# A change to a kernel

A Trainium2 kernel in raw Bass. Each change is traced through the code before it is run; then its result is given, and at the end why.

## The inputs

From the reference program:

~~~python
D_MODEL = 1024
BATCH = 1
SEQ = 512
DEPTH = 2
GRID_W = 64
CTX_LEN = 256
ROPE_THETA = 10000.0
RMS_EPS = 1e-6
GLA_HEADS = 4
GLA_DK = 64
GLA_DV = 128
GLA_RANK = 16
GLA_TAU = 16.0
GLA_CHUNK = 64
SWA_HEADS = 8
SWA_KV_HEADS = 2
SWA_HD = 64
WINDOW = 128
SWA_BLOCK = WINDOW
MLA_HEADS = 8
MLA_Q_RANK = 512
MLA_KV_RANK = 256
MLA_NOPE = 128
MLA_ROPE = 64
MLA_V = 128
MLA_BLOCK = 128
MLA_SCALE = (MLA_NOPE + MLA_ROPE) ** -0.5
N_EXPERTS = 64
TOP_K = 8
N_GROUPS = 8
TOPK_GROUPS = 4
D_EXPERT = 256
D_SHARED = 256
ROUTED_SCALE = 2.5
MOE_BLOCK = 128
EVEN_SPLITS = (GLA_HEADS * GLA_DK, GLA_HEADS * GLA_DK, GLA_HEADS * GLA_DV, GLA_HEADS * GLA_DV, GLA_RANK, GLA_RANK, SWA_HEADS * SWA_HD, SWA_KV_HEADS * SWA_HD, SWA_KV_HEADS * SWA_HD)
EVEN_IN = sum(EVEN_SPLITS)
EVEN_OUT = GLA_HEADS * GLA_DV + SWA_HEADS * SWA_HD
ODD_SPLITS = (MLA_Q_RANK, MLA_KV_RANK, MLA_ROPE)
ODD_IN = sum(ODD_SPLITS)
ODD_OUT = MLA_HEADS * MLA_V
N_EVEN = (DEPTH + 1) // 2
N_ODD = DEPTH // 2
~~~

The reference program's inputs, by name, type and shape:

~~~text
x: float32 [1, 512, 1024]
c: float32 [1, 1024]
ctx: float32 [1, 256, 1024]
c_ctx: float32 [1024]
w_mod: float32 [2, 1024, 6144]
b_mod: float32 [2, 6144]
g_mix_pre: float32 [2, 1024]
g_mix_post: float32 [2, 1024]
g_ffn_pre: float32 [2, 1024]
g_ffn_post: float32 [2, 1024]
w_in_e: float32 [1, 1024, 2336]
gla_wa2: float32 [1, 2, 16, 256]
gla_ba: float32 [1, 2, 256]
gla_norm: float32 [1, 128]
swa_sink: float32 [1, 8]
w_out_e: float32 [1, 1024, 1024]
w_in_o: float32 [1, 1024, 832]
mla_q_norm: float32 [1, 512]
mla_kv_norm: float32 [1, 256]
w_uq: float32 [1, 512, 1536]
w_ukv: float32 [1, 256, 2048]
w_out_o: float32 [1, 1024, 1024]
w_router: float32 [2, 1024, 64]
b_router: float32 [2, 64]
w_exp_gate: float32 [2, 64, 1024, 256]
w_exp_up: float32 [2, 64, 1024, 256]
w_exp_down: float32 [2, 64, 256, 1024]
w_sh_gate: float32 [2, 1024, 256]
w_sh_up: float32 [2, 1024, 256]
w_sh_down: float32 [2, 256, 1024]
~~~

## The kernel

This version passes the check below. Parts that the changes do not touch are left out, as marked.

~~~python
from contextlib import ExitStack
import numpy as np
import concourse.bass as bass
from concourse import mybir
F32 = mybir.dt.float32
I32 = mybir.dt.int32
ALU = mybir.AluOpType
ACT = mybir.ActivationFunctionType
AX = mybir.AxisListType.X
P = 128
D = 1024
KD = D // P
NCTX, NLAT = 256, 512
T = NCTX + NLAT
NT = T // P
CT = NCTX // P
DEPTH = 2
EPS = 1e-6
GH, GDK, GDV, GRANK, GTAU = 4, 64, 128, 16, 16.0
SH, SKV, SHD, WIN = 8, 2, 64, 128
MH, MQR, MKR, MN, MR, MV = 8, 512, 256, 128, 64, 128
# ... lines 22 to 97 left out
def load_mod_columns(sp, tr, layer, js, m, bcol, gcol, loaded):
    dr = tr.dram
    for s in range(2):
        for i, j in enumerate(js):
            if layer and s and j >= 2:
                continue
            sp.dma_start(m[:, s, i, :], tr.mod_raw[layer, s, j * D:(j + 1) * D].rearrange("(p k) -> p k", k=KD)) \
                .then_inc(loaded, 16)
    sp.dma_start(bcol[:], dr["b_mod"][layer, js[0] * D:(js[-1] + 1) * D].rearrange("(j p k) -> p j k", j=len(js), k=KD)) \
        .then_inc(loaded, 16)
    for i, n in enumerate(("g_mix_pre", "g_mix_post", "g_ffn_pre", "g_ffn_post")):
        sp.dma_start(gcol[:, i, :], dr[n][layer].rearrange("(p k) -> p k", k=KD)).then_inc(loaded, 16)
def start(tr):
    nc, dr = tr.nc, tr.dram
    halves, top = (slice(0, KD // 2), slice(KD // 2, KD)), (slice(0, 2), slice(SUB, SUB + 2))
    with Phase(nc) as ph:
# ... lines 114 to 121 left out
        squared, rooted = ph.sem("squared"), ph.sem("rooted")
        c_loaded, w_loaded = ph.sem("c_loaded"), [[ph.sem(f"w_loaded{i}{j}") for j in range(2)] for i in range(2)]
        silu_done, mod_done, rows_done = ph.sem("silu_done"), ph.sem("mod_done"), ph.sem("rows_done")
        turns_done, loaded, biased, ident_loaded = ph.sem("turns_done"), ph.sem("columns_loaded"), ph.sem("biased"), ph.sem("ident_loaded")
        with ph.block() as block:
            @block.sync
            def _(sp):
                sp.dma_start(c2[:, 0, :], dr["c"].rearrange("o (p k) -> (o p) k", k=KD)).then_inc(c_loaded, 16)
                sp.dma_start(c2[:, 1, :], dr["c_ctx"].rearrange("(p k) -> p k", k=KD)).then_inc(c_loaded, 16)
                w_dram = dr["w_mod"][0].rearrange("(p k) n -> p k n", k=KD)
                for i in range(2):
                    for j in range(2):
                        sp.dma_start(w[i][:, halves[j], :], w_dram[:, halves[j], i * D:(i + 1) * D]).then_inc(w_loaded[i][j], 16)
                for t in range(NT):
                    src = dr["ctx"][0, t * P:(t + 1) * P, :] if t < CT else dr["x"][0, (t - CT) * P:(t - CT + 1) * P, :]
                    sp.dma_start(tr.h[:, t, :], src).then_inc(h_loaded[t], 16)
            @block.scalar
            def _(act):
                act.dma_start(tr.ident[:], dr["c_ident"]).then_inc(ident_loaded, 16)
                act.dma_start(bcol[:], dr["b_mod"][0, 0:2 * D].rearrange("(j p k) -> p j k", j=2, k=KD)).then_inc(loaded, 16)
                act.dma_start(gcol[:, 0, :], dr["g_mix_pre"][0].rearrange("(p k) -> p k", k=KD)).then_inc(loaded, 16)
                act.wait_ge(c_loaded, 32)
                nc.scalar.activation(tr.silu_c[:].rearrange("p k s -> p s k"), c2[:], ACT.Silu).then_inc(silu_done, 1)
                for t in range(NT):
                    act.wait_ge(h_loaded[t], 16)
                    if t:
                        act.wait_ge(squared, t)
                    nc.scalar.activation(sq[:], tr.h[:, t, :], ACT.Square, accum_out=tr.h_ss[:, t:t + 1]) \
                        .then_inc(squared, 1)
                act.wait_ge(squared, NT)
                act.wait_ge(filled, 1)
                nc.scalar.activation(rt[:], tr.h_ss[:], ACT.Sqrt, bias=tr.eps[:, 0:1], scale=1.0 / D).then_inc(rooted, 1)
# ... lines 154 to 175 left out
            def _(dve):
                nc.vector.memset(tr.eps[:], EPS).then_inc(filled, 1)
                nc.vector.memset(tr.ones[:], 1.0)
                nc.vector.memset(tr.slot_row[:, :, MAXBLK:MAXBLK + 8], QUADS * T)
                nc.vector.memset(tr.blocks[:], 0)
                for i in range(2):
                    dve.wait_ge(mod_done, i + 1)
                    for b in range(2):
                        nc.vector.tensor_copy(rows[top[b], i, :], acc[i][b][top[b], :]).then_inc(rows_done, 1)
                dve.wait_ge(loaded, 32)
                dve.wait_ge(turns_done, 2)
                pre_columns(dve, tr, 0, m, bcol, gcol, biased, turned[:].rearrange("p j k s -> p s j k"))
                dve.wait_ge(rooted, 1)
                nc.vector.reciprocal(tr.h_rs[:], rt[:])
def pre_columns(dve, tr, layer, m, bcol, gcol, biased, raw=None):
# ... lines 191 to 199 left out
class ModulationEnd:
    def __init__(self, tr, ph):
        self.tr, self.nc = tr, tr.nc
# ... lines 203 to 206 left out
        self.loaded = [ph.sem(f"mod_loaded{i}") for i in range(DEPTH)]
        self.biased, self.pre_biased = ph.sem("mod_biased"), ph.sem("mod_pre_biased")
        self.rows_done, self.stored = ph.sem("mod_rows_done"), ph.sem("mod_rows_stored")
    def sync(self, sp):
        load_mod_columns(sp, self.tr, 0, (2, 3, 4, 5), self.m[0], self.bcol[0], self.gcol[0], self.loaded[0])
        load_mod_columns(sp, self.tr, 1, (0, 1, 2, 3, 4, 5), self.m[1], self.bcol[1], self.gcol[1], self.loaded[1])
# ... lines 213 to 221 left out
    def vector(self, dve):
        n = 0
        for layer in range(DEPTH):
            at = 2 * layer
            dve.wait_ge(self.loaded[layer], 16 * 13)
# ... lines 227 to 241 left out
def norm_transpose(tr, layer, uT, load_ahead):
    nc = tr.nc
    with Phase(nc) as ph:
        xn = [ph.sb(f"xn{i}", [P, D]) for i in range(2)]
        pt = [ph.ps(f"pt{i}", [P, 4, P]) for i in range(4)]
        scaled, turned, placed = ph.sem("scaled"), ph.sem("turned"), ph.sem("placed")
        placed_v = ph.sem("placed_v")
        with ph.block() as block:
            @block.sync
            def _(sp):
                load_ahead(sp)
            @block.scalar
            def _(act):
                for t in range(NT):
                    s = 1 if t < CT else 0
                    act.wait_ge(turned, 2 * t + 2)
                    for k in range(4, 8):
                        nc.scalar.activation(uT[:, k, t * P:(t + 1) * P], pt[(2 * t + 1) % 4][:, k - 4, :],
                                             ACT.Identity, bias=tr.pre_shift[:, layer, k, s:s + 1],
                                             scale=tr.pre_scale[:, layer, k, s:s + 1]).then_inc(placed, 1)
            @block.vector
            def _(dve):
                def scale(t):
                    if t >= 2:
                        dve.wait_ge(turned, 2 * (t - 1))
                    nc.vector.tensor_scalar(xn[t % 2][:], tr.h[:, t, :], tr.h_rs[:, t:t + 1], None, ALU.mult) \
                        .then_inc(scaled, 1)
                scale(0)
                for t in range(NT):
                    if t + 1 < NT:
                        scale(t + 1)
                    s = 1 if t < CT else 0
                    dve.wait_ge(turned, 2 * t + 1)
                    for k in range(4):
                        nc.vector.tensor_scalar(uT[:, k, t * P:(t + 1) * P], pt[(2 * t) % 4][:, k, :],
                                                tr.pre_scale[:, layer, k, s:s + 1], tr.pre_shift[:, layer, k, s:s + 1],
                                                ALU.mult, ALU.add).then_inc(placed_v, 1)
            @block.tensor
            def _(pe):
                for t in range(NT):
                    pe.wait_ge(scaled, t + 1)
                    for half in range(2):
                        if t >= 2:
                            pe.wait_ge(placed if half else placed_v, 4 * (t - 1))
                        for k in range(4):
                            mm = nc.tensor.transpose(pt[(2 * t + half) % 4][:, k, :],
                                                     xn[t % 2][:, half * 4 + k:D:KD], tr.ident[:])
                        mm.then_inc(turned, 1)
# ... lines 290 to 329 left out
        bank = [ph.ps(f"bank{i}", [P, 512]) for i in range(NB)]
# ... lines 331 to 355 left out
            def _(sp):
                for m, (i, s) in enumerate(items):
                    layer, n = slices[i]
                    sp.wait_ge(copied, m + 1)
                    sp.dma_start(tr.mod_raw[layer, s:s + 1, n * MC:(n + 1) * MC],
                                 rows[m % 2 * SUB:m % 2 * SUB + 1, m // 2 % ROWS, :]).then_inc(stored[m // 2 % ROWS], 16)
                for q in range(ROWS):
                    sp.wait_ge(stored[q], 16 * sum(m // 2 % ROWS == q for m in range(len(items))))
            @block.gpsimd
            def _(pool):
                for i, (layer, n) in enumerate(slices):
                    if i >= MBUF:
                        pool.wait_ge(part_done, last_item[i - MBUF])
                    pool.dma_start(wm[i % MBUF], dr["w_mod"][layer].rearrange("(p k) n -> p k n", k=KD)
                                   [:, :, n * MC:(n + 1) * MC]).then_inc(wm_loaded[i % MBUF], 16)
# ... lines 371 to 453 left out
ORDER = [list(range(NT)), list(range(CT))[::-1] + list(range(CT, NT))[::-1]]
# ... lines 455 to 467 left out
            def _(sp):
                load_ahead(sp)
            @block.gpsimd
            def _(pool):
                for i in range(2):
                    other = slice((1 - i) * GDK, (2 - i) * GDK)
                    nc.gpsimd.memset(qb[other, :, :, i, :], 0.0)
                    nc.gpsimd.memset(sm[other, :, :, i, :], 0.0)
# ... lines 476 to 496 left out
            def _(act):
                for n, c in enumerate(chunks):
                    act.wait_ge(turned, n + 1)
                    nc.scalar.copy(kbt[:, c, :, :], turn[n % 2][:]).then_inc(placed, 1)
                for s in range(NT - 1):
                    for d in range(2):
                        act.wait_ge(state, 2 * s + d + 1)
                        for i in range(2):
                            r = slice(i * GDK, (i + 1) * GDK)
                            m = nc.scalar.copy(sm[r, ORDER[d][s + 1], 2 * d:2 * d + 2, i, :], states[r, s % 2, d])
                        m.then_inc(spread, 1)
# ... lines 508 to 528 left out
def gla_outputs(tr, spare, qa, qb, kb, v, sm, gs, cat):
    nc, dr = tr.nc, tr.dram
    with Phase(nc) as ph:
# ... lines 532 to 537 left out
        ss, rt, rs = ph.sb("ss", [P, NT, GH]), ph.sb("rt", [P, NT, GH]), ph.sb("rs", [P, NT, GH])
        sc = [[ph.ps(f"sc{i}{d}", [P, GH, P]) for d in range(2)] for i in range(2)]
        op = [[ph.ps(f"o{i}{j}", [P, GH, GDV]) for j in range(2)] for i in range(2)]
        loaded, scored, masked = ph.sem("loaded"), ph.sem("scored"), ph.sem("masked")
        joined, state_done, out_added = ph.sem("joined"), ph.sem("state_done"), ph.sem("out_added")
        out_done, out_read, squared = ph.sem("out_done"), ph.sem("out_read"), ph.sem("squared")
# ... lines 544 to 546 left out
        with ph.block() as block:
            @block.sync
            def _(sp):
                sp.dma_start(mask[:], dr["c_causal"]).then_inc(loaded, 16)
                sp.dma_start(norm[:], dr["gla_norm"].to_broadcast([P, GDV])).then_inc(loaded, 16)
                modulation.sync(sp)
# ... lines 553 to 588 left out
            def _(dve):
                dve.wait_ge(loaded, 32)
# ... lines 591 to 600 left out
                def finish(c):
                    o = cat[:, c, 0:GH * GDV]
                    dve.wait_ge(rooted, c + 1)
                    nc.vector.reciprocal(rs[:, c, :], rt[:, c, :]).then_inc(inverted, 1)
                    dve.wait_ge(inverted, c + 1)
                    by_head = o.rearrange("p (h e) -> p h e", h=GH)
                    nc.vector.tensor_tensor(by_head, by_head, rs[:, c, :].unsqueeze(2).to_broadcast([P, GH, GDV]), ALU.mult) \
# ... lines 608 to 625 left out
            def _(act):
                def square(c):
                    act.wait_ge(out_added, c + 1)
                    if c:
                        act.wait_ge(squared, c)
                    for head in range(GH):
                        mm = nc.scalar.activation(sq[:, head, :], cat[:, c, head * GDV:(head + 1) * GDV], ACT.Square,
                                                  accum_out=ss[:, c, head:head + 1])
                    mm.then_inc(squared, 1)
                    act.wait_ge(squared, c + 1)
                    nc.scalar.activation(rt[:, c, :], ss[:, c, :], ACT.Sqrt, bias=tr.eps[:, 0:1], scale=1.0 / GDV).then_inc(rooted, 1)
                for c in range(NT):
                    act.wait_ge(state_done, c + 1)
                    nc.scalar.copy(cat[:, c, 0:GH * GDV].rearrange("p (h e) -> p h e", h=GH), op[c % 2][0][:]) \
                        .then_inc(out_read, 1)
                    if c:
                        square(c - 1)
                square(NT - 1)
            @block.gpsimd
            def _(pool):
                pool.wait_ge(loaded, 32)
                for c in range(NT):
                    g = gs[:, c, :].rearrange("p (h e) -> p h e", h=GH)
                    nc.gpsimd.tensor_tensor(g, g, norm[:].unsqueeze(1).to_broadcast([P, GH, GDV]), ALU.mult) \
                        .then_inc(gated, 1)
def local_attention(tr, sqT, skT, sv, cat, qkT, aT, qa, kb, carry):
# ... lines 652 to 656 left out
    def keys(t):
        if t < CT:
            return list(range(CT)), 0
        near = [j for j in (t - 1, t, t + 1) if CT <= j < NT]
        return list(range(CT)) + near, (1 if t == CT else 0)
    with Phase(nc) as ph:
        s = [ph.sb(f"s{i}", [P, SH, NK]) for i in range(2)]
        pT = ph.sb("pT", [P, CT + 3, SH, P])
# ... lines 665 to 676 left out
        reset = pT[:, CT + 2].rearrange("p h n -> p (h n)")[:, 0:T]
# ... lines 678 to 689 left out
        loaded, scored, masked = ph.sem("loaded"), ph.sem("scored"), ph.sem("masked")
# ... lines 691 to 703 left out
        with ph.block() as block:
            @block.sync
            def _(sp):
                sp.dma_start(mask[:], dr["c_band"]).then_inc(loaded, 16)
                sp.dma_start(sink[:], dr["swa_sink"].to_broadcast([P, SH])).then_inc(loaded, 16)
                sp.dma_start(swap[:], dr["c_swap"]).then_inc(rope_loaded, 16)
                sp.dma_start(rope, dr["c_rope"]).then_inc(rope_loaded, 16)
                sp.wait_ge(cleared, 1)
                for d in range(2):
                    sp.dma_start(wa[d * GRANK:(d + 1) * GRANK, d, :], dr["gla_wa2"][0, d]).then_inc(wa_loaded, 16)
                    sp.dma_start(ba[:, 2 * d:2 * d + 2], dr["gla_ba"][0, d].rearrange("(j p) -> p j", p=P),
                                 allow_slow_non_contiguous=True) \
                        .then_inc(wa_loaded, 16)
            @block.gpsimd
            def _(pool):
                pool.wait_ge(rope_loaded, 32)
                for n, x in enumerate(rotating):
                    pool.wait_ge(swapped, n + 1)
                    nc.gpsimd.tensor_tensor(x, x, rope[:, 0, :], ALU.mult).then_inc(cosines, 1)
                for x in range(4):
                    pool.wait_ge(factor_k, x + 1)
                    nc.gpsimd.tensor_tensor(kb[:, x, :], kb[:, x, :], qkT[:, 2 + x % 2, :], ALU.mult)
            @block.tensor
            def _(pe):
                def score(t, head):
                    near = keys(t)[0][CT:]
# ... lines 730 to 735 left out
                    if t == CT and head == 0:
# ... lines 737 to 809 left out
            def _(dve):
# ... lines 811 to 814 left out
                dve.wait_ge(loaded, 32)
# ... lines 816 to 870 left out
                def decays_between(t, i):
                    if 1 <= t < CT + 1 and i in (2, 5):
# ... lines 873 to 1032 left out
def router_weights(tr):
    return tr.slot_row[:, :, 0:2 * NE].bitcast(F32)
def mix_out(tr, layer, cat, vT, tiles, w, w_loaded, router_loaded):
    nc = tr.nc
    n_t = len(tiles)
    kinds = [0, 1] if tiles[0] < CT else [0]
    with Phase(nc) as ph:
        ph.adopt([w_loaded])
        mb = ph.sb("mod_b", [P, 3, len(kinds), D])
        cT = [ph.sb(f"cT{i}", [P, KD, P]) for i in range(2)]
        tmp = [ph.sb(f"tmp{i}", [P, D]) for i in range(2)]
        row = [ph.sb(f"row{i}", [P, D]) for i in range(2)]
        sq = ph.sb("sq", [P, D])
        ss, rt, rs = ph.sb("ss", [P, 2, n_t]), ph.sb("rt", [P, 2, n_t]), ph.sb("rs", [P, 2, n_t])
        cb = [ph.ps(f"cb{i}", [P, 4, P]) for i in range(2)]
        yb = [ph.ps(f"yb{i}", [P, D]) for i in range(2)]
        vb = [ph.ps(f"vb{i}", [P, 4, P]) for i in range(2)]
        loaded = ph.sem("vectors_loaded")
        cat_turned, cat_v, cat_a = ph.sem("cat_turned"), ph.sem("cat_placed_v"), ph.sem("cat_placed_a")
        y_done, squared, rooted, inverted = ph.sem("y_done"), ph.sem("squared"), ph.sem("rooted"), ph.sem("inverted")
        y_scaled, h_done, scaled, row_done = ph.sem("y_scaled"), ph.sem("h_done"), ph.sem("scaled"), ph.sem("row_done")
        row_stored = [ph.sem(f"row_stored{i}") for i in range(2)]
        v_turned, v_v, v_a = ph.sem("v_turned"), ph.sem("v_placed_v"), ph.sem("v_placed_a")
        with ph.block() as block:
            @block.sync
            def _(sp):
                sp.dma_start(router_weights(tr), tr.dram["w_router"][layer].rearrange("(p q k) e -> p q (k e)", q=QUADS, k=2)) \
                    .then_inc(router_loaded, 16)
                for i in range(3):
                    for s in kinds:
                        sp.dma_start(mb[:, i, s, :], mod_vector(tr, layer, i, s)).then_inc(loaded, 16)
                for n, t in enumerate(tiles):
                    sp.wait_ge(row_done, n + 1)
                    sp.dma_start(tr.rows_x[t * P:(t + 1) * P, :], row[n % 2][:]).then_inc(row_stored[n % 2], 16)
                sp.wait_ge(row_stored[0], 16 * ((n_t + 1) // 2))
                sp.wait_ge(row_stored[1], 16 * (n_t // 2))
            @block.tensor
            def _(pe):
                def turn_cat(n):
                    for half in range(2):
                        if n:
                            pe.wait_ge(cat_a if half else cat_v, n)
                        for k in range(4):
                            mm = nc.tensor.transpose(cb[half][:, k, :], cat[:, tiles[n], half * 4 + k:D:KD], tr.ident[:])
                        mm.then_inc(cat_turned, 1)
                def turn_v(n):
                    pe.wait_ge(row_done, n + 1)
                    for half in range(2):
                        if n:
                            pe.wait_ge(v_a if half else v_v, n)
                        for k in range(4):
                            mm = nc.tensor.transpose(vb[half][:, k, :], row[n % 2][:, half * 4 + k:D:KD], tr.ident[:])
                        mm.then_inc(v_turned, 1)
                turn_cat(0)
                pe.wait_ge(w_loaded, 16)
                for n in range(n_t):
                    if n + 1 < n_t:
                        turn_cat(n + 1)
                    pe.wait_ge(cat_v, n + 1)
# ... lines 1092 to 1097 stand in the diff
                                                  w[:, k, half * 512:(half + 1) * 512],
                                                  start=(k == 0), stop=(k == KD - 1))
                    mm.then_inc(y_done, 1)
                    if n:
                        turn_v(n - 1)
                turn_v(n_t - 1)
            @block.scalar
            def _(act):
                def place_cat(n):
                    act.wait_ge(cat_turned, 2 * n + 2)
                    if n >= 2:
                        act.wait_ge(y_done, n - 1)
                    nc.scalar.copy(cT[n % 2][:, 4:8, :], cb[1][:]).then_inc(cat_a, 1)
                def root(n, which, src):
                    if 2 * n + which:
                        act.wait_ge(squared, 2 * n + which)
                    nc.scalar.activation(sq[:], src, ACT.Square, accum_out=ss[:, which, n:n + 1]).then_inc(squared, 1)
                    act.wait_ge(squared, 2 * n + which + 1)
                    nc.scalar.activation(rt[:, which, n:n + 1], ss[:, which, n:n + 1], ACT.Sqrt,
                                         bias=tr.eps[:, 0:1], scale=1.0 / D).then_inc(rooted, 1)
                def place_v(n):
                    act.wait_ge(v_turned, 2 * n + 2)
                    nc.scalar.copy(vT[:, tiles[n], 4:8, :], vb[1][:]).then_inc(v_a, 1)
                place_cat(0)
                for n, t in enumerate(tiles):
                    if n + 1 < n_t:
                        place_cat(n + 1)
                    act.wait_ge(y_done, n + 1)
                    root(n, 0, yb[n % 2][:])
                    act.wait_ge(h_done, n + 1)
                    root(n, 1, tr.h[:, t, :])
                    if n:
                        place_v(n - 1)
                place_v(n_t - 1)
            @block.vector
            def _(dve):
                def place_cat(n):
                    dve.wait_ge(cat_turned, 2 * n + 1)
                    if n >= 2:
                        dve.wait_ge(y_done, n - 1)
                    nc.vector.tensor_copy(cT[n % 2][:, 0:4, :], cb[0][:]).then_inc(cat_v, 1)
                def place_v(n):
                    dve.wait_ge(v_turned, 2 * n + 1)
                    nc.vector.tensor_copy(vT[:, tiles[n], 0:4, :], vb[0][:]).then_inc(v_v, 1)
                def invert(n, which):
                    dve.wait_ge(rooted, 2 * n + which + 1)
                    nc.vector.reciprocal(rs[:, which, n:n + 1], rt[:, which, n:n + 1]).then_inc(inverted, 1)
                    dve.wait_ge(inverted, 2 * n + which + 1)
                place_cat(0)
                dve.wait_ge(loaded, 16 * 3 * len(kinds))
                for n, t in enumerate(tiles):
# ... lines 1149 to 1178 stand in the diff
PAIRS_AT, LAST_AT, LAST_BUT_ONE_AT, STORED_AT, STEADY_AT, OVER_AT = (2 * NE + i for i in range(6))
EARLY_AT = P
def tile_major(cat):
    return cat[:].rearrange("p t (k c) -> p t k c", k=KD)
PRELOADED = 3
def carve(flat, *sizes):
    at, parts = 0, []
    for n in sizes:
        parts.append(flat[:, at:at + n])
        at += n
    return parts
def route(tr, layer, vT, picks, tiles, ring, xg, s_hT, s_sg, gu_landed, down_landed, router_loaded):
    nc, dr = tr.nc, tr.dram
    n_t = len(tiles)
    HALF, HOTS, SHARED, SCRATCH = n_t // 2, 2, 4, 3
    order = load_order(layer)
    with Phase(nc) as ph:
        sel, m8, lT = carve(ring[:, SCRATCH, :], n_t * NE, n_t * NG * 8, HALF * P)
        wr, sel = router_weights(tr), sel.rearrange("p (n e) -> p n e", e=NE)
        m8, lT = m8.rearrange("p (n g x) -> p n g x", g=NG, x=8), lT.rearrange("p (n t) -> p n t", t=P)
        _, in_block, in_row, repeat, iota = carve(ring[:, 0, :], n_t * (2 * NE + TOPK), HOTS * TOPK * MAXBLK,
                                                  HOTS * TOPK * P, QUADS * P, P)
        repeat = repeat.rearrange("p (q n) -> p q n", q=QUADS)
        in_block = in_block.rearrange("p (h k n) -> p h k n", h=HOTS, k=TOPK)
        in_row = in_row.rearrange("p (h k n) -> p h k n", h=HOTS, k=TOPK)
        bias = ph.sb("bias", [P, NE])
        before, name = ph.sb("before", [P, P]), ph.sb("name", [P, NT, TOPK])
        sorting = ph.sb("sorting", [P, 9, NE])
        rank_at, wide_of, ready, limit, steady, is_filler, home = (sorting[:, x, :] for x in range(7))
        own, favour = sorting[:, 7, 0:1], sorting[:, 8, :]
        quad, row_of = ph.sb("quad", [P, 1]), ph.sb("row_of", [P, 1])
        A, B = [P, n_t, NE], [P, TOPK, MAXBLK]
        dest, d8, weight = picks
        score = ph.sb("score", A)
        chosen = ph.sb("chosen", [P, n_t + 1, NE])
        grp, grp2, top4 = ph.sb("grp", [P, n_t, 12]), ph.sb("grp2", [P, n_t, 12]), ph.sb("top4", [P, n_t, 8])
        g8, pen, top = ph.sb("g8", [P, n_t, 8]), ph.sb("pen", [P, n_t, NG]), ph.sb("top", [P, n_t, 8])
        wsum, wrec = ph.sb("wsum", [P, n_t]), ph.sb("wrec", [P, n_t])
        E = [P, NE]
        count, lanes_i = ph.sb("count", E, I32), ph.sb("lanes_i", E, I32)
        lanes, order_key, base, one64 = (ph.sb(x, E) for x in ("lanes", "order_key", "base", "one64"))
        junk = [ph.sb(f"junk{i}", E) for i in range(4)]
        col = {x: ph.sb(x, [P, 1]) for x in ("key_col", "lanes_col", "larger", "code_col", "late", "fits", "held",
                                             "lane_home", "fillers_in", "lane_word", "free_col")}
        places, codes = ph.sb("places", [P, 2, NE]), ph.sb("codes", E)
        ordered = ph.sb("ordered", [P, 2, NE])
        thirds, alone_i = ph.sb("thirds", E, I32), ph.sb("alone_i", E, I32)
        rest, ends, turns, lags, lane_ends, lane_starts, lane_n, turn_ends, begun, kinds, last_use, over, mine, lane_over, lane_mine = \
            (ph.sb(x, E) for x in ("rest", "ends", "turns", "lags", "lane_ends", "lane_starts", "lane_n", "turn_ends", "begun",
                                   "kinds", "last_use", "over", "mine", "lane_over", "lane_mine"))
        cols = ph.sb("cols", [P, 3])
        latest, newest, halves = ph.sb("latest", [P, 3]), ph.sb("newest", [1, 1]), ph.sb("halves", [1, 2], I32)
        total = ph.sb("total", [REST + 1, 2])
        total_i = ph.sb("total_i", [REST + 1, 2], I32)
        K8 = [P, n_t, TOPK]
        code, rank_i, kind_i, lag_i, step_i, inner_i, lane_i, third_i, slot, block_i, row_i = \
            (ph.sb(x, K8, I32) for x in ("code", "rank_i", "kind_i", "lag_i", "step_i", "inner_i", "lane_i", "third_i",
                                         "slot", "block_i", "row_i"))
        limit8, flex, lead, cut, near, apart8, at_block, at_row = \
            (ph.sb(x, K8) for x in ("limit8", "flex", "lead", "cut", "near", "apart8", "at_block", "at_row"))
# ... lines 1239 to 1252 left out
        loaded, tabled = ph.sem("bias_loaded"), ph.sem("tables_loaded")
# ... lines 1254 to 1262 left out
        with ph.block() as block:
            @block.sync
            def _(sp):
                sp.dma_start(bias[:], dr["b_router"][layer:layer + 1].to_broadcast([P, NE])).then_inc(loaded, 16)
# ... lines 1267 to 1284 left out
            def _(pe):
                pe.wait_ge(router_loaded, 16)
                for k in range(KD):
                    for hf in range(2):
                        lo = tiles[0] + hf * HALF
# ... lines 1290 to 1292 left out
                def shared_part(first, count):
                    for x in range(first, first + count):
# ... lines 1295 to 1301 left out
                        mm = shared_product(nc, s_gu[g % 3], ring, vT, tiles, parts[g], breadth, k)
# ... lines 1303 to 1344 left out
            def _(act):
                for i, x in enumerate(("w_sh_gate", "w_sh_up")):
                    d = ring[:, 4, 0:2 * KD * DE].rearrange("p (i k n) -> p i k n", i=2, k=KD)[:, i]
                    act.dma_start(d, dr[x][layer].rearrange("(p k) n -> p k n", k=KD)).then_inc(s_loaded, 16)
                act.wait_ge(logits, 1)
                nc.scalar.activation(score[:].rearrange("p (s n) e -> p s (n e)", s=2), lg[:, :, 0:HALF * NE],
                                     ACT.Sigmoid).then_inc(scored, 1)
                for g in range(here):
                    m, cols = g // 2, slice(0, breadth * P)
                    act.wait_ge(s_done, g + 1)
                    if m >= 2:
                        act.wait_ge(s_made, m - 1)
                    if g % 2 == 0:
                        nc.scalar.activation(s_sg[m % 2][:, cols], s_gu[g % 3][:, cols], ACT.Silu).then_inc(s_read, 1)
                    else:
                        nc.scalar.copy(s_up[m % 2][:, cols], s_gu[g % 3][:, cols]).then_inc(s_read, 1)
            @block.gpsimd
            def _(pool):
                for q in range(2):
                    nc.gpsimd.memset(xg[q][:], 0.0)
                for m in range(here // 2):
                    h, f, _ = parts[2 * m]
                    pool.wait_ge(s_read, 2 * m + 2)
                    nc.gpsimd.tensor_tensor(s_hT[:, f, h * breadth:(h + 1) * breadth, :].rearrange("p n t -> p (n t)"),
                                            s_sg[m % 2][:, 0:breadth * P], s_up[m % 2][:, 0:breadth * P], ALU.mult).then_inc(s_made, 1)
            @block.vector
            def _(dve):
# ... lines 1372 to 1382 left out
                dve.wait_ge(loaded, 16)
# ... lines 1384 to 1454 left out
                nc.vector.tensor_scalar(kinds[:], steady, -3.0, fits, ALU.add, ALU.mult)
# ... lines 1456 to 1458 left out
                link(nc.vector.scalar_tensor_tensor(kinds[:], junk[0][:], 4.0, kinds[:], ALU.mult, ALU.add))
                link(nc.vector.tensor_scalar(kinds[:], kinds[:], 3.0, None, ALU.add))
                link(nc.vector.scalar_tensor_tensor(junk[1][:], rank_at, col["larger"][:, 0:1], kinds[:],
# ... lines 1462 to 1544 left out
                for n, t in enumerate(tiles):
# ... lines 1546 to 1567 left out
def experts(tr, layer, cat, ring, xg, picks, tiles, s_hT, s_sg, gu_landed, down_landed):
# ... lines 1569 to 1571 left out
    n_t = len(tiles)
# ... lines 1573 to 1577 left out
    kinds = [0, 1] if tiles[0] < CT else [0]
# ... lines 1579 to 1584 left out
    with Phase(nc) as ph:
# ... lines 1586 to 1596 left out
        yb = [y4[:, i, :] for i in range(2)]
        ph.adopt(gu_landed + down_landed)
        y_done, shared_landed = ph.sem("y_done"), ph.sem("shared_landed")
# ... lines 1600 to 1614 left out
        ss, rt, rs = ph.sb("ss", [P, n_t]), ph.sb("rt", [P, n_t]), ph.sb("rs", [P, n_t])
# ... lines 1616 to 1620 left out
        added, squared, rooted = ph.sem("added"), ph.sem("squared"), ph.sem("rooted")
        h_squared, h_rooted = ph.sem("h_squared"), ph.sem("h_rooted")
        inverted, scaled, h_done, out_stored = ph.sem("inverted"), ph.sem("scaled"), ph.sem("h_done"), ph.sem("out_stored")
# ... lines 1624 to 1626 left out
        def table(eng, at, low, high, row=REST):
            return eng.value_load(tr.blocks[row:row + 1, at:at + 1], min_val=low, max_val=high)
# ... lines 1629 to 1644 left out
        with ph.block() as block:
            @block.sync
            def _(sp):
                def entry(row, at, low, high):
                    return sp.value_load(tr.blocks[row:row + 1, bass.ds(at, 1)], min_val=low, max_val=high)
# ... lines 1650 to 1654 left out
                def begin_down(kind, x, e, freed):
                    slot = x % S1 if kind == "steady" else S1 + x % S2
                    place = homes[x % S1] if kind == "steady" else filler_homes[x % S2]
                    if freed is not None:
                        sp.wait_ge(y_done, freed)
# ... lines 1660 to 1685 left out
                with sp.If(steady_steps > STEADY[layer]):
                    with sp.Fori(0, -(-(MOST[layer] - STEADY[layer]) // S1)) as o:
                        with sp.If(o * S1 + STEADY[layer] < steady_steps):
                            for j in range(S1):
                                g = o * S1 + (STEADY[layer] + j)
                                slot = (STEADY[layer] + j) % S1
                                with sp.If(g < steady_steps):
# ... lines 1693 to 1696 left out
                                    sp.wait_ge(y_done, freed)
# ... lines 1698 to 1702 left out
                sp.wait_ge(y_done, over)
                sp.wait_ge(y_done, freed[0])
# ... lines 1705 to 1708 left out
                for j, (n, k) in enumerate(seq):
                    if j in GOT_FROM[1:]:
                        sp.wait_ge(y_done, freed[GOT_FROM.index(j)])
# ... lines 1712 to 1718 left out
                    sp.dma_start(got[j % BUFS], y[tiles[n], :, TOPK - 1 - k, :]).then_inc(fetched[j % BUFS], 16)
                if last:
                    for n, t in enumerate(tiles):
                        sp.wait_ge(h_done, n + 1)
                        sp.dma_start(tr.out[0, (t - CT) * P:(t - CT + 1) * P, :], tr.h[:, t, :]).then_inc(out_stored, 16)
                    sp.wait_ge(out_stored, 16 * n_t)
            @block.gpsimd
            def _(pool):
# ... lines 1727 to 1770 left out
                for s in kinds:
                    pool.dma_start(post[:, s, :], mod_vector(tr, layer, 3, s)).then_inc(post_loaded, 16)
            @block.tensor
            def _(pe):
# ... lines 1775 to 1799 left out
                def down(q, g, s, turn, word, read=True):
# ... lines 1801 to 1807 left out
                    for half in range(2):
                        cols = slice(half * 512, (half + 1) * 512)
                        for k in range(2):
                            for j, rows in enumerate(lane):
                                mm = nc.tensor.matmul(yb[half][rows, :], hT[q][:, k, rows], (mine if j else other)[:, k, cols],
                                                      start=(k == 0), stop=(k == 1))
                    mm.then_inc(y_done, 1)
# ... lines 1815 to 1830 left out
                for x, g in enumerate(left):
                    for k in range(KD):
                        mm = shared_product(nc, s_gu[x], ring, vT, tiles, parts[g], breadth, k)
# ... lines 1834 to 1884 left out
            def _(act):
# ... lines 1886 to 1888 left out
                def read_y(q, g, n16):
                    act.wait_ge(y_done, g + 1)
                    if n16 is not None:
                        act.wait_ge(stored[q], n16)
                    nc.scalar.copy(ys[q][:, 512:D], yb[1]).then_inc(y_a, 1)
# ... lines 1894 to 1914 left out
                def place_y(n):
                    act.wait_ge(taken, by_pe.index(seq.index((n, for_pe[n][-1]))) + 1)
                    nc.scalar.copy(cat[:, tiles[n], :].rearrange("p (i n) -> p i n", i=2),
                                   y_of[n % 2]).then_inc(s_y_placed, 1)
                def root(n):
                    act.wait_ge(shared_added, n + 1)
                    if n:
                        act.wait_ge(squared, n)
                    nc.scalar.activation(sq, f[n % HELD], ACT.Square, accum_out=ss[:, n:n + 1]).then_inc(squared, 1)
                    act.wait_ge(squared, n + 1)
                    nc.scalar.activation(rt[:, n:n + 1], ss[:, n:n + 1], ACT.Sqrt, bias=tr.eps[:, 0:1],
                                         scale=1.0 / D).then_inc(rooted, 1)
                def square_h(n):
                    act.wait_ge(h_done, n + 1)
                    if n:
                        act.wait_ge(h_squared, n)
                    nc.scalar.activation(h_sq, tr.h[:, tiles[n], :], ACT.Square,
                                         accum_out=tr.h_ss[:, tiles[n]:tiles[n] + 1]).then_inc(h_squared, 1)
# ... lines 1933 to 1950 left out
            def _(dve):
# ... lines 1952 to 1964 left out
                def read_y(q, g, n16):
                    dve.wait_ge(y_done, g + 1)
                    if n16 is not None:
                        dve.wait_ge(stored[q], n16)
                    nc.vector.tensor_copy(ys[q][:, 0:512], yb[0]).then_inc(y_v, 1)
# ... lines 1970 to 1985 left out
                third = (len(tiles) + 2) // 3
# ... lines 1987 to 1999 left out
                pick_weights(range(2 * third, len(tiles)))
# ... lines 2001 to 2012 left out
                def finish(n):
                    t = tiles[n]
                    if n == 0:
                        dve.wait_ge(post_loaded, 16 * len(kinds))
                    dve.wait_ge(rooted, n + 1)
                    nc.vector.reciprocal(rs[:, n:n + 1], rt[:, n:n + 1]).then_inc(inverted, 1)
                    dve.wait_ge(inverted, n + 1)
                    if n >= 2:
                        dve.wait_ge(h_done, n - 1)
                    nc.vector.scalar_tensor_tensor(fs[n % 2], f[n % HELD], rs[:, n:n + 1],
                                                   post[:, 1 if t < CT else 0, :], ALU.mult, ALU.mult) \
                        .then_inc(scaled, 1)
                    dve.wait_ge(scaled, n + 1)
                    nc.vector.tensor_tensor(tr.h[:, t, :], tr.h[:, t, :], fs[n % 2], ALU.add).then_inc(h_done, 1)
                for d, j in enumerate(by_dve):
# ... lines 2028 to 2030 left out
                    if k == 1:
                        if n >= HELD:
                            dve.wait_ge(scaled, n - HELD + 1)
# ... lines 2034 to 2039 left out
                    if k == TOPK - 1 and n % 2:
                        for i in (n - 1, n):
# ... lines 2042 to 2044 left out
                            nc.vector.tensor_tensor(fi, fi, cat[:, tiles[i], :], ALU.add).then_inc(shared_added, 1)
# ... lines 2046 to 2061 left out
def feed_forward(tr, layer, cat, tiles, router_loaded):
    n_t = len(tiles)
    with ExitStack() as st:
# ... lines 2065 to 2072 left out
        route(tr, layer, tile_major(cat), picks, tiles, ring, xg, s_hT, s_sg, gu_landed, down_landed, router_loaded)
        experts(tr, layer, cat, ring, xg, picks, tiles, s_hT, s_sg, gu_landed, down_landed)
# ... lines 2075 to 2078 left out
def shared_product(nc, out, ring, vT, tiles, part, breadth, k):
    h, f, i = part
    w = ring[:, 4, 0:2 * KD * DE].rearrange("p (i k n) -> p i k n", i=2, k=KD)
    lo = tiles[0] + h * breadth
    return nc.tensor.matmul(out[:, 0:breadth * P].rearrange("p (n t) -> p n t", t=P), w[:, i, k, f:DE:2],
                            vT[:, lo:lo + breadth, k, :], start=(k == 0), stop=(k == KD - 1))
def load_w_in_o(eng, tr, w, loaded):
    w_dram = tr.dram["w_in_o"][0].rearrange("(p k) n -> p k n", k=KD)
    eng.dma_start(w[:, :, ODD_IN:KR2], w_dram[:, :, ODD_IN - MR:ODD_IN]).then_inc(loaded, 16)
    eng.dma_start(w[:, :, 0:ODD_IN], w_dram).then_inc(loaded, 16)
def load_w_uq(eng, tr, wn, wr, loaded):
    uq = tr.dram["w_uq"][0].rearrange("(p k) (h n) -> k p h n", k=MQR // P, h=MH)
    for k in range(MQR // P):
        eng.dma_start(wn[:, k], uq[k][:, :, 0:MN]).then_inc(loaded, 16)
        eng.dma_start(wr[:, k], uq[k][:, :, MN:MN + MR]).then_inc(loaded, 16)
def odd_project(tr, uT, cqT, ckvT, krT, w, w_loaded, load_ahead):
# ... lines 2095 to 2097 left out
    with Phase(nc) as ph:
# ... lines 2099 to 2101 left out
        ss, rt, rs = ph.sb("ss", [P, NT, 2]), ph.sb("rt", [P, NT, 2]), ph.sb("rs", [P, NT, 2])
        row = [ph.sb(f"row{i}", [P, MQR + MKR]) for i in range(2)]
# ... lines 2104 to 2107 left out
        loaded, rope_done, down_done = ph.sem("loaded"), ph.sem("rope_done"), ph.sem("down_done")
        squared, rooted, inverted = ph.sem("squared"), ph.sem("rooted"), ph.sem("inverted")
        rows_done, turned, placed = ph.sem("rows_done"), ph.sem("turned"), ph.sem("placed")
        with ph.block() as block:
            @block.sync
            def _(sp):
                sp.dma_start(gq[:], dr["mla_q_norm"][0].rearrange("(p k) -> p k", k=KQ)).then_inc(loaded, 16)
                sp.dma_start(gk[:], dr["mla_kv_norm"][0].rearrange("(p k) -> p k", k=KK)).then_inc(loaded, 16)
                load_ahead(sp)
            @block.tensor
            def _(pe):
# ... lines 2119 to 2124 left out
                def down(t):
# ... lines 2126 to 2128 left out
                    if t >= CT:
# ... lines 2130 to 2136 left out
                def turn(t):
# ... lines 2138 to 2140 left out
                    if t >= CT:
                        for k in range(KQ):
                            nc.tensor.transpose(tq[:, k, :], row[t % 2][:, k:MQR:KQ], tr.ident[:])
                    for k in range(KK):
                        mm = nc.tensor.transpose(tk[:, k, :], row[t % 2][:, MQR + k:MQR + MKR:KK], tr.ident[:])
# ... lines 2146 to 2152 left out
            def _(act):
                for hf in range(2):
                    act.wait_ge(rope_done, hf + 1)
                    nc.scalar.copy(krT[:, hf * HALF:(hf + 1) * HALF], rb[hf][:, 0:HALF])
                n = 0
                for t in range(NT):
                    act.wait_ge(down_done, t + 1)
                    for i, (src, width) in enumerate(((qb[t % 2][:], MQR), (kb[t % 2][:, 0:MKR], MKR))):
                        if i == 0 and t < CT:
                            continue
                        if n:
                            act.wait_ge(squared, n)
                        nc.scalar.activation(sq[:, 0:width], src, ACT.Square, accum_out=ss[:, t, i:i + 1]) \
                            .then_inc(squared, 1)
                        n += 1
                        act.wait_ge(squared, n)
                        nc.scalar.activation(rt[:, t, i:i + 1], ss[:, t, i:i + 1], ACT.Sqrt, bias=tr.eps[:, 0:1],
                                             scale=1.0 / width).then_inc(rooted, 1)
            @block.vector
            def _(dve):
                dve.wait_ge(loaded, 32)
                n = 0
                def place(t):
                    dve.wait_ge(turned, t + 1)
                    if t >= CT:
                        q = t - CT
# ... lines 2179 to 2183 left out
                for t in range(NT):
                    first = 0 if t >= CT else 1
                    n += 2 - first
                    dve.wait_ge(rooted, n)
                    nc.vector.reciprocal(rs[:, t, first:2], rt[:, t, first:2]).then_inc(inverted, 1)
# ... lines 2189 to 2191 left out
                    if t >= CT:
                        nc.vector.tensor_scalar(row[t % 2][:, 0:MQR], qb[t % 2][:], rs[:, t, 0:1], None, ALU.mult)
                    nc.vector.tensor_scalar(row[t % 2][:, MQR:MQR + MKR], kb[t % 2][:, 0:MKR], rs[:, t, 1:2], None,
# ... lines 2195 to 2212 left out
        bank = [ph.ps(f"bank{i}", [P, 512]) for i in range(NB)]
# ... lines 2214 to 2229 left out
            def _(sp):
                sp.dma_start(wk[:].rearrange("p k h n -> p k (h n)"),
                             dr["w_ukv"][0].rearrange("(p k) n -> p k n", k=KK)).then_inc(kv_loaded, 16)
                sp.dma_start(swap[:], dr["c_swap"]).then_inc(rope_loaded, 16)
                sp.dma_start(rope[:], dr["c_rope"]).then_inc(rope_loaded, 16)
            @block.gpsimd
            def _(pool):
                pool.wait_ge(rope_loaded, 32)
                for n, x in enumerate(rotating):
                    pool.wait_ge(swapped, n + 1)
                    nc.gpsimd.tensor_tensor(x, x, rope[:, 0, :], ALU.mult).then_inc(cosines, 1)
# ... lines 2241 to 2295 left out
            def _(act):
                for n, job in enumerate(jobs):
                    if engines[n] == "act":
                        dst, cnt = target(*job)
                        act.wait_ge(product, n + 1)
                        nc.scalar.copy(dst, bank[n % NB][:, 0:cnt]).then_inc(read_act, 1)
def latent_attention(tr, qnT, qrT, knT, krT, v, cat, spare, load_ahead):
# ... lines 2303 to 2317 left out
    with Phase(nc) as ph:
# ... lines 2319 to 2339 left out
        with ph.block() as block:
            @block.sync
            def _(sp):
                sp.wait_ge(attended, 2)
                load_ahead(sp)
# ... lines 2345 to 2414 left out
            def _(dve):
# ... lines 2416 to 2429 left out
                def norm(couple, i):
# ... lines 2431 to 2437 left out
                    nc.vector.tensor_tensor(cat[:, CT:NT, h * MV:(h + 1) * MV], turn[n % 2][:],
# ... lines 2439 to 2485 left out
def odd_mixer(tr, layer):
    nc = tr.nc
    with ExitStack() as st:
# ... lines 2489 to 2491 left out
        with ExitStack() as st:
# ... lines 2493 to 2512 left out
            mix_out(tr, layer, cat, tile_major(cat), list(range(CT, NT)), w, out_loaded, router_loaded)
        feed_forward(tr, layer, cat, list(range(CT, NT)), router_loaded)
def build(nc, dram, out):
    tr = Trunk(nc, dram, out)
# ... lines 2517 to 2520 left out
        tr.h = sb("h", [P, NT, D])
        tr.slot_pair = sb("slot_pair", [P, MAXBLK + 8], I32)
        tr.slot_row, tr.blocks = sb("slot_row", [P, QUADS, MAXBLK + 8], I32), sb("blocks", [REST + 1, MAXBLK + 16], I32)
        tr.w8 = sb("w8", [P, NT, TOPK])
        tr.pre_scale, tr.pre_shift = sb("pre_scale", [P, DEPTH, KD, 2]), sb("pre_shift", [P, DEPTH, KD, 2])
        tr.silu_c = sb("silu_c", [P, KD, 2])
        tr.h_ss, tr.h_rs = sb("h_ss", [P, NT]), sb("h_rs", [P, NT])
        tr.ident, tr.ones, tr.eps = sb("ident", [P, P]), sb("ones", [P, P]), sb("eps", [P, 1])
        tr.mod_raw = nc.dram_tensor("mod_raw", [DEPTH, 2, 6 * D], F32)
        tr.mod_row = nc.dram_tensor("mod_row", [DEPTH, 4, 2, D], F32)
        tr.rows_x = nc.dram_tensor("rows_x", [T, D], F32)
        tr.rows_y = nc.dram_tensor("rows_y", [T * TOPK, D], F32)
# ... lines 2533 to 2606 left out
~~~

## The check

Each version is built for the chip and then run in the instruction-level simulator with its race detector on. The run must end, and the outputs must be finite and agree with the reference within bounds. A version can fail by a data race, a semaphore race, a deadlock, NaN or inf, wrong values, a read of memory that it has not written, or a refusal by the build. The simulator fills memory that was never written with NaN and refuses most reads of bytes that still belong to an earlier tile.

## Change 1, to the kernel above

~~~diff
--- before.py
+++ after.py
@@ -1092,6 +1092,7 @@
                     pe.wait_ge(cat_a, n + 1)
                     if n >= 2:
                         pe.wait_ge(y_scaled, n - 1)
+                        pe.wait_ge(squared, 2 * (n - 2) + 1)
                     for half in range(2):
                         for k in range(KD):
                             mm = nc.tensor.matmul(yb[n % 2][:, half * 512:(half + 1) * 512], cT[n % 2][:, k, :],
@@ -1149,30 +1150,26 @@
                     s = 1 if t < CT else 0
                     if n + 1 < n_t:
                         place_cat(n + 1)
+                    dve.wait_ge(y_done, n + 1)
+                    if n:
+                        dve.wait_ge(row_done, n)
+                    nc.vector.tensor_tensor(tmp[0][:], yb[n % 2][:], mb[:, 0, s, :], ALU.mult).then_inc(y_scaled, 1)
+                    dve.wait_ge(y_scaled, n + 1)
                     invert(n, 0)
+                    nc.vector.scalar_tensor_tensor(tr.h[:, t, :], tmp[0][:], rs[:, 0, n:n + 1], tr.h[:, t, :],
+                                                   ALU.mult, ALU.add).then_inc(h_done, 1)
+                    dve.wait_ge(h_done, n + 1)
+                    nc.vector.tensor_tensor(tmp[1][:], tr.h[:, t, :], mb[:, 1, s, :], ALU.mult).then_inc(scaled, 1)
+                    dve.wait_ge(scaled, n + 1)
+                    invert(n, 1)
                     if n >= 2:
-                        dve.wait_ge(row_done, n - 1)
-                    nc.vector.scalar_tensor_tensor(tmp[n % 2][:], yb[n % 2][:], rs[:, 0, n:n + 1], mb[:, 0, s, :],
-                                                   ALU.mult, ALU.mult).then_inc(y_scaled, 1)
-                    dve.wait_ge(y_scaled, n + 1)
-                    nc.vector.tensor_tensor(tr.h[:, t, :], tr.h[:, t, :], tmp[n % 2][:], ALU.add).then_inc(h_done, 1)
-                    dve.wait_ge(h_done, n + 1)
-                    invert(n, 1)
-                    nc.vector.scalar_tensor_tensor(tmp[n % 2][:], tr.h[:, t, :], rs[:, 1, n:n + 1], mb[:, 1, s, :],
-                                                   ALU.mult, ALU.mult).then_inc(scaled, 1)
+                        dve.wait_ge(row_stored[n % 2], 16 * (n // 2))
+                        dve.wait_ge(v_turned, 2 * (n - 1))
+                    nc.vector.scalar_tensor_tensor(row[n % 2][:], tmp[1][:], rs[:, 1, n:n + 1], mb[:, 2, s, :],
+                                                   ALU.mult, ALU.add).then_inc(row_done, 1)
                     if n:
                         place_v(n - 1)
                 place_v(n_t - 1)
-            @block.gpsimd
-            def _(pool):
-                pool.wait_ge(loaded, 16 * 3 * len(kinds))
-                for n, t in enumerate(tiles):
-                    s = 1 if t < CT else 0
-                    pool.wait_ge(scaled, n + 1)
-                    if n >= 2:
-                        pool.wait_ge(row_stored[n % 2], 16 * (n // 2))
-                        pool.wait_ge(v_turned, 2 * (n - 1))
-                    nc.gpsimd.tensor_tensor(row[n % 2][:], tmp[n % 2][:], mb[:, 2, s, :], ALU.add).then_inc(row_done, 1)
 WORDS, OWNERS, FREED, REST = 0, 1, 2, 32
 BESIDE = 1024
 FILLER_AT, FILLER_END_AT = 0, NE
~~~

### Trace

1. The diff, hunk by hunk (all in `mix_out`).
- Hunk 1, TensorE: adds `pe.wait_ge(squared, 2 * (n - 2) + 1)` before the matmuls into `yb[n % 2]`.
- Hunk 2, VectorE: the multiply by `mb[:, 0]` moves ahead of `invert(n, 0)`, reads `yb[n % 2]` (PSUM), writes `tmp[0]`, waits on `y_done` and `row_done`, increments `y_scaled`. The `tr.h` update, the `tmp[1]` write and the `row[n % 2]` write follow, with `h_done`, `scaled`, `row_done`.
- Hunk 2, end: the GpSimd block goes, with its waits on `loaded`, `scaled`, `row_stored`, `v_turned`.

2. Shapes. `yb = [ph.ps(f"yb{i}", [P, D]) ...]` is 1024 fp32 columns, 4 KiB per partition, two banks on all 128 partitions. `cb` takes 2 banks, `yb` 4, `vb` 2: 8 in all, unchanged. No tile is added. The odd layer calls with tiles 2..5 (`n_t` = 4); the even layer's call is left out.

3. Who touches `yb[n % 2]` on trip n? TensorE writes it and ends with `mm.then_inc(y_done, 1)`. Matmuls complete in program order, so `y_done` = n+1 covers both halves. ScalarE runs `act.wait_ge(y_done, n + 1)` then `root(n, 0, yb[n % 2][:])`, whose Square reads both banks. VectorE now runs `dve.wait_ge(y_done, n + 1)` then `tensor_tensor(tmp[0][:], yb[n % 2][:], mb[:, 0, s, :], ALU.mult)`, which reads the same two banks. The read after the matmul is closed on both engines by `y_done`.

4. What kept the two readers apart before? `invert(n, 0)` stood first, with `dve.wait_ge(rooted, 2 * n + 1)`. That count comes from the Sqrt, which follows `act.wait_ge(squared, 2 * n + which + 1)`, so the Square of `yb` had completed before VectorE read it. After the change `invert(n, 0)` stands behind the read.

5. Does another wait order the readers? Trip 0 on VectorE: `place_cat(0)` waits `cat_turned` >= 1, then `loaded`, then `place_cat(1)` waits `cat_turned` >= 3, then `y_done` >= 1. Trip 0 on ScalarE: `cat_turned` >= 2, `cat_turned` >= 4, `y_done` >= 1, Square of `yb[0]`. The chains through TensorE carry `cat_a` and `cat_v`, which precede `y_done` = 1 and say nothing about either read. ScalarE does not wait on `y_scaled`, and VectorE meets `rooted` only afterwards. One increment releases both reads of `yb[0]`.

6. Middle and last trips. Trip 2: VectorE waits `y_done` >= 3 and `row_done` >= 2; its latest knowledge of ScalarE is `rooted` >= 4 from `invert(1, 1)`, while the Square of `yb[0]` for n = 2 raises `squared` to 5. ScalarE's latest knowledge of VectorE is `h_done` >= 2 and, through `place_v(0)` and `v_turned` >= 2, `row_done` >= 1. Neither covers `y_scaled` = 3. The last trip of the odd layer (n = 3, `yb[1]`, `squared` 7 against `rooted` 6) has the same gap.

7. Are two reads a fault? The Trainium skill, PSUM — Partial Sum Buffer, states that any two of TensorE, ScalarE and VectorE on one bank and quadrant at once raise the collision error, a ScalarE read against a VectorE read included, and that colliding readers mostly get wrong data. Its rule is to guard by bank and quadrant with a semaphore. Here both engines read all four quadrants of both banks with no semaphore between them. This is an unordered PSUM bank conflict, first on trip 0.

8. The new TensorE wait. For n = 2 it asks `squared` >= 1, the Square of `yb[0]` from trip 0; for n = 3, `squared` >= 3, the Square of `yb[1]` from trip 1. ScalarE alone increments `squared`, each Square behind `act.wait_ge(squared, 2 * n + which)`, so each count has one meaning. With `pe.wait_ge(y_scaled, n - 1)` the overwrite of `yb` waits for both readers. It orders TensorE only and leaves step 7 open.

9. `tmp[0]`, now used every trip. The write on trip n must follow the read by the `tr.h` update on trip n-1; `dve.wait_ge(h_done, n + 1)` of that earlier trip confirms it. The read follows `dve.wait_ge(y_scaled, n + 1)`. `tmp[1]` is written on trip n after `dve.wait_ge(row_done, n)`, which covers the `row` instruction of trip n-1 that read it; its own read follows `dve.wait_ge(scaled, n + 1)`. Both are written before their first read.

10. `rs` and `tr.h`. Each `rs` column is read after `dve.wait_ge(inverted, 2 * n + which + 1)` inside `invert`. ScalarE's Square of `tr.h[:, t, :]` waits `h_done` >= n+1; VectorE afterwards only reads that SBUF tile, so no write is exposed.

11. The removed GpSimd waits. `loaded` is already awaited by `dve.wait_ge(loaded, 16 * 3 * len(kinds))`. `scaled`, `row_stored[n % 2]` >= 16·(n // 2) and `v_turned` >= 2(n-1) move over unchanged: for n = 2, 16 and 2, the store and both transposes of `row[0]`; for n = 3, 16 on `row_stored[1]` and 4. `row_done` still rises once per trip.

12. Is there a cycle? VectorE trip 2 needs `v_turned` >= 2 from `turn_v(0)`, issued in TensorE's trip 1 and needing `row_done` >= 1. `place_cat(3)` on trip 2 needs `cat_turned` >= 7 from `turn_cat(3)`, which follows `turn_v(0)` and needs `cat_v` >= 3 from trip 1. TensorE's trip 2 matmuls need `squared` >= 1 and `y_scaled` >= 1, both from trip 0. `turn_v(1)` needs `row_done` >= 2 and `v_v` >= 1, given in VectorE's trip 1. ScalarE's `place_v(n - 1)` needs `row_done` >= n, available before trip n of VectorE. Every wait points to earlier work, so the run can end.

13. Values and operands. h becomes (y·mb0)·rs0 + h, and row becomes (h·mb1)·rs1 + mb2: the old formulas with the two multiplies swapped, a rounding difference in fp32. The new `tensor_tensor` takes one PSUM input, within the limit of one for VectorE. Every SBUF operand starts at partition 0.

14. Weighing. The SBUF buffers, the counts and the arithmetic all close. One fault remains: the VectorE and ScalarE reads of `yb[n % 2]`, released by the same `y_done` count with nothing between them. The missing order holds on every schedule and is met at trip 0 of the first `mix_out`, before any wrong value could reach an output. The forecast is a PSUM bank conflict reported as a race; a pass would need the detector to let read against read through.

Verdict before the run: it fails with a data race (chance of passing: 12 in 100).

### Result

The version failed with a data race.

~~~text
PsumBankConflict: PSUM bank conflict (core 0): Activation READ(p7_yb0) and the earlier DVE READ(p7_yb0) both use PSUM bank 2, partitions 0-31, and nothing orders them: the earlier instruction is DVE instruction #872 and engine Activation is only synchronized with DVE instructions through #870.
Prior Instruction I-4649 : DVE TensorTensor wait:S[p7_y_done]>=1 out=[dt.float32@p7_tmp0_set:[[1024, 128], [1, 1024]]] in=[dt.float32@p7_yb0_set:[[1024, 128], [1, 1024]], dt.float32@p7_mod_b_set+1024:[[6144, 128], [1, 1024]]] op=AluOpType.mult  update:S[p7_y_scaled]++1
Current Instruction I-4559 : ACT Activation wait:S[p7_y_done]>=1 out=[dt.float32@p7_sq_set:[[1024, 128], [1, 1024]], dt.float32@p7_ss_set:[[12, 128], [1, 1]]] in=[dt.float32@p7_yb0_set:[[1024, 128], [1, 1024]], 0, 1, 0] func=ActivationFunctionType.Square  update:S[p7_squared]++1
~~~

## Trying a fix

Steps 5 and 7 found it: `y_done` >= 1 alone releases the DVE `TensorTensor` #872 and the Activation `Square`, both reading `p7_yb0` in bank 2. DVE must wait for the Square at `squared` >= 2n+1; this keeps the multiply ahead of `invert(n, 0)`.

~~~diff
--- before.py
+++ after.py
@@ -1154,4 +1154,5 @@
                     if n:
                         dve.wait_ge(row_done, n)
+                    dve.wait_ge(squared, 2 * n + 1)
                     nc.vector.tensor_tensor(tmp[0][:], yb[n % 2][:], mb[:, 0, s, :], ALU.mult).then_inc(y_scaled, 1)
                     dve.wait_ge(y_scaled, n + 1)
~~~

The count 2n+1 is reached only when the Square of `yb[n % 2]` completes, so the DVE read follows it on every trip. That Square needs nothing from VectorE's current multiply, so no cycle arises. The next `squared` increment waits for `h_done` >= n+1 and so follows the new wait. The remaining risk is a fault in the moved `row_stored` and `v_turned` waits that the first message hid, which steps 9 to 12 make unlikely. Chance of passing: 93 in 100.

The patched version passed the check.

The pass confirms that ordering the DVE read behind the Square removes the reported conflict, and that the moved waits hold; the patched version was not run on a chip. The patch cures the fault and gives up only the overlap of the two reads. `pe.wait_ge(squared, 2 * (n - 2) + 1)` is redundant with it, since `y_scaled` now implies it. ScalarE could instead wait for `y_scaled` >= n+1 before `root(n, 0, ...)`; that order was not run.

## Why change 1 failed

The rule that decides the case comes from the Trainium skill, PSUM — Partial Sum Buffer: two engines must not use one bank and quadrant at once, reads against reads included. Before the change, the `rooted` wait in `invert(n, 0)` kept VectorE's read behind the Square.

A chip would be harmed too (not run): that page reports the collision error, status 1004, and mostly wrong data for colliding readers when the accesses overlap.

The trace in hindsight. Steps 4 and 5 decided it, and step 7 supplied the rule; they hold. Step 2 left the even layer's call open; the message's `ss` row of 12 gives `n_t` = 6, so the failure came in that call, on trip 0 as step 14 expected. The doubt in step 14, whether the detector lets read against read through, is settled: it reports them. The failing run stopped at the conflict, so it did not test steps 8 to 13 to the end; the pass of the patched version agrees with them.

To carry over. When a change moves one engine's access to PSUM, a read included, ahead of a wait, check whether that wait was the one that ordered it against another engine's access to the same bank and quadrant. A shared wait on the producing matmul does not order two readers.
